# A change to a kernel

A Trainium2 kernel in raw Bass. Each change is traced through the code before it is run; then its result is given, and at the end why.

## The inputs

From the reference program:

~~~python
D_MODEL = 2048
BATCH = 1
SEQ = 256
DEPTH = 1
N_HEADS = 8
N_KV_HEADS = 2
HEAD_DIM = 128
ATTN_WIDTH = N_HEADS * HEAD_DIM
KV_WIDTH = N_KV_HEADS * HEAD_DIM
ROPE_THETA = 500000.0
ROPE_FRACTION = 4
IDX_HEADS = 16
IDX_DIM = 64
TOPK_MAX = 256
Q_BLOCK = 128
POOL_GROUPS = 4
POOL_WINDOWS = (2, 4, 8, 16)
POOL_WIDTH = D_MODEL - ATTN_WIDTH
POOL_GROUP_DIM = POOL_WIDTH // POOL_GROUPS
MIX_WIDTH = ATTN_WIDTH + POOL_WIDTH
N_EXPERT_GROUPS = 4
EXPERTS_PER_GROUP = 8
N_EXPERTS = N_EXPERT_GROUPS * EXPERTS_PER_GROUP
EXPERT_TOPK = 2
D_EXPERT = 512
NORM_EPS = 1e-6
PROJ_SPLITS = (ATTN_WIDTH, KV_WIDTH, KV_WIDTH, IDX_HEADS * IDX_DIM, IDX_DIM, IDX_HEADS, POOL_WIDTH)
PROJ_WIDTH = sum(PROJ_SPLITS)
DEPTH_2 = 2
BLOCK = 128
LRU_WIDTH = 1024
LRU_BLOCKS = 8
LRU_BLOCK_DIM = LRU_WIDTH // LRU_BLOCKS
CONV_WIDTH = 4
LRU_C = 8.0
SWA_Q_HEADS = 16
SWA_KV_HEADS = 2
SWA_HEAD_DIM = 64
SWA_GROUP = SWA_Q_HEADS // SWA_KV_HEADS
SWA_WIDTH = SWA_Q_HEADS * SWA_HEAD_DIM
WINDOW = 128
def setup_inputs(seed=0):
    out = dict(first_inputs(seed))
    for name, value in second_inputs(seed + 1).items():
        if name != "x":
            out[name + "_2"] = value
    return out
def setup_inputs(seed=0):
    import zlib
    import numpy as np
    out = dict(_drawn_inputs(seed))
    spreads = {}
    factors = {'norm1_g': 5.511,
     'q_norm_g': 8.0,
     'k_norm_g': 8.0,
     'pool_scale': 5.719,
     'norm2_g': 3.677,
     'l0_gate_x_b_2': 64.0,
     'l0_gate_a_b_2': 64.0,
     'l0_sinks_2': 7.796,
     'l1_q_norm_2': 8.0,
     'l1_kv_norm_2': 8.0,
     'l1_lambda_q1_2': 21.667,
     'l1_lambda_q2_2': 17.362,
     'l1_subln_2': 36.375,
     'l0_conv_b_2': 3.555}
    for name, (base, spread) in spreads.items():
        noise = np.random.default_rng([zlib.crc32(name.encode()), seed]).standard_normal(out[name].shape)
        drawn = base * np.exp(spread * noise) if base else spread * noise
        out[name] = __import__('jax').numpy.asarray(drawn.astype(out[name].dtype))
    for name, factor in factors.items():
        out[name] = (out[name] * factor).astype(out[name].dtype)
    return out
~~~

## The kernel

This version passes the check below. Parts that the changes do not touch are left out, as marked.

~~~python
from contextlib import ExitStack
import numpy as np
import concourse.bass as bass
from concourse import mybir
ALU = mybir.AluOpType
ACT = mybir.ActivationFunctionType
AX = mybir.AxisListType
F32 = mybir.dt.float32
F32R = mybir.dt.float32r
I32 = mybir.dt.int32
P = 128
D = 2048
S = 256
# ... lines 14 to 51 left out
def constants():
# ... lines 53 to 60 left out
    for n, (head, rd, theta) in enumerate(((128, 32, 500000.0), (64, 16, 500000.0), (64, 64, 10000.0))):
        half = rd // 2
# ... lines 63 to 92 left out
LAST_OUT = ("wc", KD - 1)
HEADS = {"wb": 4, "wc": 5}
SPARE = {("wb", 2): 0, ("wb", 3): 1, ("wc", 2): 0, ("wc", 3): 1, ("wc", 4): 2}
# ... lines 96 to 117 left out
class Order:
# ... lines 119 to 126 left out
        self.halves_of = {}
        self.keys = []
        self.lo_by = []
        self.last_use = {}
        self.acc = []
# ... lines 132 to 136 left out
    def add(self, engine, *step):
        assert step not in self.at[engine], step
        self.steps[engine].append(step)
        self.at[engine][step] = len(self.steps[engine])
# ... lines 141 to 152 left out
    def load(self, n=1, by="dve"):
        for key, h in self.ahead[:n]:
            q = len(self.halves)
            self.halves.append([])
            self.keys.append(key)
            self.halves_of.setdefault(key, []).append(q)
            for unit, part in sources(key, h):
                self.halves[q].append(len(self.pieces))
                self.piece(unit, part, 6 * P if key[0] == "uq" else HALF, by, "lo", q)
            self.add("act", "hi", q)
            self.add(by, "lo", q)
            self.lo_by.append(by)
        del self.ahead[:n]
# ... lines 166 to 184 left out
    def proj(self, x, halves=None, post=None, loads=1, between=None, first=0):
# ... lines 186 to 296 left out
def order_a():
# ... lines 298 to 321 left out
    def scale_first(g):
# ... lines 323 to 325 left out
        for c in range(4 * g, 4 * g + 4):
            o.add("dve", "hl", "x0", c)
    def modulate(g):
        for c in range(4 * g, 4 * g + 5):
# ... lines 330 to 332 left out
            if c > 4 * g:
                o.add("dve", "hl", "x", c - 1)
    o.will_split([("p", n) for n in range(8)])
    for g in range(4):
        b = ADA_FIRST[g]
        for q in range(4):
            if g == 3 and q == 0:
                o.load(2)
# ... lines 341 to 352 left out
            if (g, q) == (3, 1):
                first = o.halves_of["p", 0][0]
                o.add("pe", "part", ("p", 0), 0)
                o.last_use[first] = ("part", ("p", 0), 0)
# ... lines 357 to 363 left out
    o.load(3)
    left = [(b, q) for b in (*ADA_FIRST[4:], *range(8, 24)) for q in range(4)]
    owed = [0.95]
    def between(rate=ADA_RATE[1]):
# ... lines 368 to 372 left out
        while owed[0] >= 1 and left:
            owed[0] -= 1
            b, q = left.pop(0)
# ... lines 376 to 385 left out
    for n in range(8):
        o.proj(("p", n), between=shifts, first=int(n == 0))
# ... lines 388 to 390 left out
    def topk(qt, part):
        o.add("dve", "topk", qt, part)
    def index():
        i = idx.pop(0)
        o.add("pe", "idx", i)
        o.add("act", "evac", ("idx", i))
        o.add("dve", "idx", i)
    def halfway(x):
        calls = [0]
        def step():
# ... lines 401 to 403 left out
            if calls[0] == 1 and x[1]:
                index()
        return step if x[0] == "q" else (lambda: between(ADA_RATE[2])) if x[0] == "qi" else between
    for x, post in rest:
        o.proj(x, post=post, between=halfway(x))
        if x in pool_at:
            o.add("dve", "pool", *pool_at[x])
        if x in pmm_at:
            for dc in range(2):
                item = ("pmm", (pmm_at[x], dc))
                o.add("pe", *item)
                o.acc.append(item)
                o.add("act", "evac", item)
        if x[0] == "q" and x[1]:
            index()
# ... lines 419 to 421 left out
    ada(*left.pop(0))
    index()
    while len(left) % 4:
        ada(*left.pop(0))
    index()
# ... lines 427 to 431 left out
    for n in range(KD):
        o.proj(("wp", n), halves=[o.halves_of["wo", n][0]], post="res", between=after if 0 < n < 14 else None)
# ... lines 434 to 441 left out
        if n == 13:
            o.split_mix("wo", 0)
            while len(left) % 4 or 23 - len(left) // 4 < 19:
                if len(left) % 4 == 0:
                    ada_t(23 - len(left) // 4)
                ada(*left.pop(0))
# ... lines 448 to 454 left out
    o.misc.append(("ssum", "wo"))
    def last():
        between(ADA_RATE[4])
    for n in range(KD):
        o.proj(("wo", n), halves=[o.halves_of["wo", n][1]], post="res", between=last)
# ... lines 460 to 470 left out
    o.add("dve", "ssum", "wo")
    o.add("act", "sqrtn", "wo")
    o.add("dve", "logits")
    for tt in range(NT):
        for q in range(4):
            o.add("pe", "h2t", (tt, q))
            o.acc.append(("h2t", (tt, q)))
# ... lines 478 to 492 left out
def order_bc():
    o = Order()
    rest = [(name, n) for name, lo, hi in (("bs", 0, 4), ("lx", 0, 4), ("bq", 4, 8), ("lx", 4, 8), ("bs", 4, 8), ("lg", 0, 8))
            for n in range(lo, hi)]
    o.will_split([("bq", n) for n in range(4)] + [("bk",), ("bv",)] + rest)
    o.will_split_mix("wb")
    ahead = [("cq", n) for n in range(6)] + [("ckv", n) for n in range(4)] + [("kr", 0)]
    ahead += [(name, n) for name in ("dk", "dq") for n in range(8)]
    ahead += [("dv", n, h) for n in range(4) for h in range(2)]
    ahead += [(name, n) for name in ("dg", "mg") for n in range(8)]
    ahead += [("uq", 4), ("uq", 5), ("uq", 0), ("uq", 1), ("ukv", 0), ("ukv", 1)]
    ahead += [("uq", 2), ("uq", 3)]
# ... lines 505 to 541 stand in the diff
    def lru_gates(p):
        for n in (2 * p, 2 * p + 1):
            o.add("pe", "lgate", n)
            if n % 2:
                o.acc.append(("lgate", n))
            o.add("act", "evac", ("lgate", n))
# ... lines 548 to 556 left out
    gates = [("lx", 3), ("bq", 6), ("lx", 6), ("bs", 5)]
    for x in rest:
        o.proj(x)
        if x in starts:
            o.job(jobs.pop(0))
# ... lines 562 to 565 left out
        if x in gates:
            p = gates.index(x)
# ... lines 568 to 581 left out
    for n in range(KD):
        o.proj(("wb", n), post="res", first=int(n < HEADS["wb"]))
    o.misc.append(("ssum", "cq"))
    for n in range(6):
        o.proj(("cq", n))
        o.lagged.append((2, o.sum_squares, ("cq", n)))
        if n == 1:
            o.add("dve", "ssum", "wb")
            o.add("act", "sqrtn", "wb")
        if n == 2:
            o.add("dve", "rstd", "wb")
    o.drain()
    o.add("dve", "ssum", "cq")
    o.add("act", "sqrtn", "cq")
    o.misc.append(("ssum", "ckv"))
    for n in range(4):
        o.proj(("ckv", n))
# ... lines 599 to 602 left out
    o.add("dve", "ssum", "ckv")
    o.add("act", "sqrtn", "ckv")
    o.add("dve", "ckvn")
    o.misc.append(("rcol2",))
    o.proj(("kr", 0), post="r")
# ... lines 608 to 610 left out
    for x in [(name, n) for name in ("dk", "dq") for n in range(8)]:
        o.proj(x)
        if latent:
            z = latent.pop(0)
            o.add("act", "ch", *z)
            o.add("dve", "cl", *z)
    for n in range(4):
        o.proj(("dv", n))
# ... lines 619 to 628 left out
    for k, x in enumerate([(name, n) for name in ("dg", "mg") for n in range(8)]):
        o.proj(x)
        if k % 2 == 0:
            j = djobs.pop(0)
# ... lines 633 to 639 left out
    def q_up(u):
        for h, c in enumerate((2 * u, 2 * u + 1)):
            o.proj(("qn", c) if c < 8 else ("qr", c - 8), halves=[o.halves_of["uq", u][h]],
                   post=None if c < 8 else "r")
    def kv_up(u):
        for c in (2 * u, 2 * u + 1):
            o.proj(("kn", c), halves=[o.halves_of["ukv", u][0]], loads=c % 2)
        o.proj(("vm", u), halves=[o.halves_of["ukv", u][1]])
# ... lines 648 to 659 left out
    for c in range(4, 8):
        o.proj(("kn", c), halves=[o.halves_of["ukv", c // 2][0]], loads=c % 2)
    o.job(mjobs[2])
    for u in (2, 3):
        o.proj(("vm", u), halves=[o.halves_of["ukv", u][1]])
    o.job(mjobs[3])
    o.mix_head("wc", 0, 1)
    for n in range(KD):
        o.proj(("wc", n), post="res", first=int(n < HEADS["wc"]))
    o.drain()
    o.add("dve", "ssum", "wc")
    o.add("act", "sqrtn", "wc")
    o.add("dve", "rstd", "wc")
    o.add("pe", "rwide")
    for g in range(len(FINAL)):
        o.add("dve", "final", g)
    return o
def chunks_of(m):
    return (8 * (m // 4) + m % 4, 8 * (m // 4) + m % 4 + 4)
A = order_a()
BC = order_bc()
def paired(k, o, p):
    u, lo, _ = o.pieces[p]
    return k == 0 and o.units[u][0] == "ada" and lo == 0 and p % LAND[k] < LAND[k] - 1
def arrivals(k, o):
    at, count, p = [], [0] * LAND[k], 0
    while p < len(o.pieces):
        slot = p % LAND[k]
        count[slot] += 1
        for _ in range(2 if paired(k, o, p) else 1):
# ... lines 690 to 693 left out
def program(nc, t):
    with ExitStack() as ctx:
        def sb(name, shape, dt=F32):
            return ctx.enter_context(nc.sbuf_tensor(name, shape, dt))
        def sem(name):
            return ctx.enter_context(nc.semaphore(name))
# ... lines 700 to 746 left out
        acc = [ctx.enter_context(nc.psum_tensor(f"acc{i}", [P, 512], F32)) for i in range(2)]
        psS = ctx.enter_context(nc.psum_tensor("psS", [P, 4, S], F32))
        psT = ctx.enter_context(nc.psum_tensor("psT", [P, NT, 4, P], F32))
        psO = ctx.enter_context(nc.psum_tensor("psO", [P, 4, P], F32))
        psM = ctx.enter_context(nc.psum_tensor("psM", [P, 512], F32))
        bankS = [psS[:, 0:2, :].rearrange("p a b -> p (a b)"), psS[:, 2:4, :].rearrange("p a b -> p (a b)")]
        bankT = [psT[:, n, :, :].rearrange("p a b -> p (a b)") for n in range(2)]
# ... lines 754 to 761 left out
        moe = {n: sem(n) for n in ("pick_ready", "g_full", "g_copied", "gt_full", "xg_ready", "w_used",
                                   "h_copied", "ht_full", "hs_ready", "silu_done", "at_ready", "oe_ready",
                                   "sct_full", "sct_copied", "scj_ready", "scw_ready", "y_full", "y_added",
# ... lines 765 to 789 left out
        rcol, rq = small[:, 202:204], small[:, 204:206]
# ... lines 791 to 821 left out
        def moe_out(m):
            a = chunks_of(m)[0]
            return X[:, a:a + 5:4, :]
# ... lines 825 to 855 left out
        def _(sp):
            sp.dma_start(col[:, :], t["cols"]).then_inc(table_in, 16)
            sp.dma_start(cst[:, 0:P], t["const"][:, 0:P]).then_inc(table_in, 16)
            def stream(k, o, src, tiles=None):
                for p, (u, lo, floats) in enumerate(o.pieces):
# ... lines 861 to 881 left out
                    if o.units[u] == ("wi", 0) and lo:
                        sp.wait_ge(done[0]["pe"], A.at["pe"][("proj", ("p", 7))])
# ... lines 884 to 887 left out
            for s in early + list(range(4, SLOTS)):
# ... lines 889 to 892 left out
                elif s == 4:
                    sp.wait_ge(done[0]["pe"], max(A.at["pe"][("proj", ("wo", KD - 1))], A.at["pe"][("adaT", 23)]))
# ... lines 895 to 909 left out
                sp.wait_ge(done[1]["dve"], BC.at["dve"][("final", g)])
                sp.dma_start(t["out"][:, c:c + n, :], W(MIX + c, n)).then_inc(out_done, 16)
            sp.wait_ge(out_done, 16 * len(FINAL))
        @block.tensor
        def _(pe):
            def needs(k, engine, o, *step):
# ... lines 916 to 921 stand in the diff
            OE = W(mOE, 2).rearrange("p a s -> p (a s)")
            SJ = W(mSJ, 4)
            SW = W(mSW).rearrange("p a s -> p (a s)").rearrange("p (t c) -> p t c", t=NT)
            H2 = W(mH2, 16).rearrange("p a s -> p (a s)").rearrange("p (t d) -> p t d", t=NT)
            def gather(i):
                pe.wait_ge(moe["pick_ready"], i + 1)
# ... lines 928 to 932 left out
            def gather_t(i):
                pe.wait_ge(moe["g_copied"], i + 1)
                for c in range(4):
                    mm = pe.transpose(bGT[:, P * c:P * c + P], GS[:, P * c:P * c + P], ident)
                mm.then_inc(moe["gt_full"], 1)
            def spread(i):
                pe.wait_ge(moe["scw_ready"], i + 1)
                pe.wait_ge(moe["g_copied"], i + 2)
# ... lines 941 to 949 stand in the diff
                pe.wait_ge(unit_in[k][slot], value)
                return land[k][:, p % LAND[k], :]
            def attention(k, o, kind, j, jobs):
                n = jobs.index(j)
                qt, nk = qt_of(j), keys_of(j)
                q = slice(P * qt, P * qt + P)
                if kind == "S":
# ... lines 957 to 966 left out
                    elif j[0] == "b":
                        _, g, hh, _ = j
                        for c in range(2):
                            for half in range(2):
                                r = slice(64 * half, 64 * half + 64)
                                mm = pe.matmul(psS[:, 2 * half + c, 0:nk], W(bQ + 4 * g + 2 * hh + c)[r, 0, q],
                                               W(bK + g)[r, 0, 0:nk], start=True, stop=True, tile_position=(64 * half, 0))
                    elif j[0] == "d":
                        needs(k, "act", o, "evac", ("dq", 2 * j[1] + 1))
                        needs(k, "pool", o, "rms", ("dk", 2 * j[1] + 1))
                        for c in range(2):
                            for half in range(2):
                                r = slice(64 * half, 64 * half + 64)
                                mm = pe.matmul(psS[:, 2 * half + c, 0:nk], W(cDQ + 2 * j[1] + c)[r, 0, q],
                                               W(cDK + 2 * j[1] + c)[r, 0, 0:nk], start=True, stop=True,
                                               tile_position=(64 * half, 0))
                    else:
                        needs(k, "act", o, "evac", ("kn", 4 * j[1] + 3))
                        needs(k, "dve", o, "rot", ("qr", 3))
                        for c in range(2):
                            for half in range(2):
                                h = 4 * j[1] + 2 * c + half
                                pe.matmul(psS[:, 2 * half + c, 0:nk], W(cQN + h)[:, 0, q], W(cKN + h)[:, 0, 0:nk],
                                          start=True, stop=False)
                            for half in range(2):
                                r = slice(64 * half, 64 * half + 64)
                                mm = pe.matmul(psS[:, 2 * half + c, 0:nk], W(cQR + 2 * j[1] + c)[r, 0, q],
                                               W(cKR)[r, 0, 0:nk], start=False, stop=True, tile_position=(64 * half, 0))
# ... lines 995 to 1021 left out
            def product(k, o, x, i, bank):
                name, n = x if len(x) > 1 else (x[0], 0)
                last = True
                if name in ("qn", "qr"):
                    c = n if name == "qn" else 8 + n
                    q, rows, cols, wide = o.halves_of["uq", c // 2][c % 2], range(6), slice(0, 6 * P), False
                elif name == "kn":
                    q, rows, cols, wide = o.halves_of["ukv", n // 2][0], range(6, 10), slice(512 * (n % 2), 512 * (n % 2) + 512), False
                elif name == "vm":
                    q, rows, cols, wide = o.halves_of["ukv", n][1], range(6, 10), slice(0, HALF), True
                elif name in ("wp", "wo"):
                    h = int(name == "wo")
                    q, rows, cols, wide = o.halves_of["wo", n][h], range(8 - 8 * h, 16 - 8 * h), slice(0, HALF), False
                elif name in PAIRS:
                    q, rows, cols, wide = o.halves_of[(*x, i // 2)][i % 2], range(4 * i, 4 * i + 4), slice(0, HALF), True
                    last = i == 3
                else:
                    q, rows, cols, wide = o.halves_of[x][i], range(8 * i, 8 * i + 8), slice(0, HALF), False
# ... lines 1040 to 1053 left out
                if x == ("bq", 0):
                    order = [c - rows[0] for m in range(4 * i, 4 * i + 4) for c in chunks_of(m)]
                terms = [(a, b, c, kk) for kk in order for a, b, c in ((wh, HH, 0), (wl, HH, 1), (wh, HL, 2))]
                normed = {("p", 0): "x0", ("k", 0): "x", ("bq", 0): "moe", ("cq", 0): "wb"}.get(x)
                for tt in range(NT if wide else 1):
                    for z, (w, h, term, kk) in enumerate(terms):
                        if normed and term == 0:
                            needs(k, "dve", o, "hl", normed, rows[kk])
# ... lines 1062 to 1066 left out
                        if wide:
                            mm = pe.matmul(bank[:, S * tt:S * tt + S], h[rows[kk]][:, P * tt:P * tt + P], w[:, kk, :],
                                           start=(z == 0 and i == 0 and tt == 0), stop=stop, skip_group_check=True)
                        else:
                            mm = pe.matmul(bank[:, 0:S], w[:, kk, :], h[rows[kk]], start=(z == 0 and i == 0), stop=stop)
                mm.then_inc(done[k]["pe"], 1)
            READ = {"adaT": "adaT", "wiT": "wi", "ssx": "ssx", "nrm": "nrm", "rot": "rot", "cum": "place", "ssum": "ssum", "rcol": "rcol", "dn": "dn", "bvT": "bvT", "qss": "qrms", "beforeT": "list", "rcol2": "rcol2"}
            FIRST_SS = (("wb", KD - 1), ("cq", 0), ("ckv", 0))
            LAST = {"cq": 5, "ckv": 3}
            def run(k, o):
# ... lines 1077 to 1079 left out
                def bank_of(step):
                    if step[1] in SPARE:
# ... lines 1082 to 1086 left out
                        return (*bankS, psM[:, :])[SPARE[step[1]]]
                    n = o.acc.index(step)
                    if n >= 2:
                        prev = o.acc[n - 2]
                        x = prev[1] if prev[0] == "proj" else prev
                        needs(k, evac_by(x), o, "evac", x)
                    return acc[n % 2]
                def misc_free(item):
                    n = o.misc.index(item)
# ... lines 1096 to 1098 left out
                for step in o.steps["pe"]:
# ... lines 1100 to 1103 left out
                    if what in ("proj", "part"):
                        x = step[1]
                        i = step[2] if what == "part" else {"v": 3, "dv": 3, "qn": 0, "qr": 0, "kn": 0, "vm": 0, "wp": 0, "wo": 0}.get(x[0], 1)
                        product(k, o, x, i, bank_of(("proj", x)))
                        continue
                    if what == "ada":
# ... lines 1110 to 1112 left out
                        bank = psM[:, :] if b in o.small_bank else bankO
# ... lines 1114 to 1120 left out
                        for c in range(4):
                            mm = pe.matmul(bank[CAP * c:CAP * c + CAP, :], cB[:, 4 * q + c, :], w[c // 2][:, c % 2, :],
                                           start=(q == 0), stop=(q == 3), tile_position=(0, CAP * c))
                    elif what == "adaT":
# ... lines 1125 to 1129 left out
                        bank = psM[:, :] if step[1] in o.small_bank else bankT[1]
                        for c in range(4):
                            mm = pe.transpose(bank[:, P * c:P * c + P], AD[:, P * c:P * c + P], ident)
# ... lines 1133 to 1147 left out
                    elif what == "shiftW":
                        needs(k, "dve", o, "cols")
                        needs(k, "dve", o, "soft", 3)
                        mm = pe.matmul(bankS[0][:, 0:36], ones[:, :], W(36)[:, 0, 0:36], start=True, stop=True)
                    elif what == "logit":
                        n = step[1]
                        if n == 0:
                            misc_free(("ssum", "wo"))
                        needs(k, "dve", o, "res", ("wo", n))
# ... lines 1157 to 1159 left out
                    elif what == "ss" and step[1][0] == "wo":
                        needs(k, "dve", o, "sqsum", step[1])
# ... lines 1162 to 1165 left out
                    elif what == "ss" and step[1][0] == "wc":
                        x = step[1]
                        first = x != LAST_OUT
                        if first:
                            misc_free(("ssum", "wc"))
                            needs(k, "dve", o, "sqsum", x)
# ... lines 1172 to 1175 left out
                        for tt in range(NT):
                            mm = pe.matmul(psM[:, tt:tt + 1], sq[:, P * tt:P * tt + P], ones[:, 0:1],
                                           start=(first and tt == 0), stop=not first, skip_group_check=True)
                    elif what == "rwide":
                        needs(k, "dve", o, "rstd", "wc")
                        for tt in range(NT):
                            mm = pe.matmul(psM[:, P * tt:P * tt + P], ones[:, :], W(dRT)[:, 0, P * tt:P * tt + P], start=True, stop=True)
                    elif what == "ss":
                        x = step[1]
                        if x in FIRST_SS:
                            misc_free(("ssum", x[0]))
                        sq = W((aSQ if k == 0 else dSQ) + x[1] % 2)[:, 0, :]
                        if x[0] in ("wo", "wb"):
                            needs(k, "dve", o, "sqsum", x)
                            sq = W(aSA if k == 0 else dSA)[:, 0, :]
                        else:
                            needs(k, "act", o, "evac", x)
                        mm = pe.matmul(psM[:, 0:S], ones[:, :], sq, start=(x in FIRST_SS), stop=(x[1] == LAST.get(x[0], KD - 1)))
                    elif what == "scat":
                        m = step[1]
                        if m == 0:
                            needs(k, "dve", o, "weigh_out")
# ... lines 1198 to 1206 stand in the diff
                            mm = pe.matmul(psM[:, 0:S], ones[:, :], squares(0)[:, S * half:S * half + S],
                                           start=(half == 0), stop=(half == 1))
                    elif what in ("rcol", "rcol2"):
                        misc_free(step)
                        needs(k, "dve", o, "rstd", "moe" if what == "rcol" else "wb")
                        RT = W(dRT)[:, 0, :]
# ... lines 1213 to 1218 left out
                    elif what == "nrm":
# ... lines 1220 to 1222 left out
                        mm = pe.matmul(psM[:, 0:S], ones[:, :], W(aSQ + nr.index(x) % 2)[:, 0, :], start=True, stop=True)
                    elif what == "rot":
                        x = step[1]
                        n = o.early.index(step) if step in o.early else None
# ... lines 1227 to 1238 left out
                        mm = pe.matmul((bankS[x[1] % 2] if x[0] == "qr" else psM if n is None else bankT[0])[:, 0:S], K(rot_of(x)), rot_chunk(x), start=True, stop=True)
                    elif what == "idx":
# ... lines 1241 to 1243 left out
                        i = idx.index(step[1])
# ... lines 1245 to 1247 left out
                        for half in range(2):
                            r = slice(64 * half, 64 * half + 64)
                            mm = pe.matmul(psS[:, 2 * half, 0:nk], W(aQI + c)[r, 0, P * qt:P * qt + P],
                                           W(aKI)[r, 0, 0:nk], start=True, stop=True, tile_position=(64 * half, 0))
# ... lines 1252 to 1259 left out
                    elif what == "pmm":
# ... lines 1261 to 1264 left out
                        bank = bank_of(step)
                        for c in range(2):
                            mm = pe.matmul(bank[:, 0:S], PW[:, g, c, P * dc:P * dc + P], pooled(g)[:, c, :],
# ... lines 1268 to 1277 left out
                    elif what == "keep_busy":
                        for _ in range(9):
                            mm = pe.matmul(bankS[1][:, 0:S], ones[:, :], X[:, 0, :], start=True, stop=True)
# ... lines 1281 to 1287 left out
                    elif what == "h2t":
                        tt, q = step[1]
                        bank = bank_of(step)
                        needs(k, "dve", o, "res", ("wo", KD - 1))
                        for c in range(4):
                            mm = pe.transpose(bank[:, P * c:P * c + P], X[:, 4 * q + c, P * tt:P * tt + P], ident)
                    elif what == "lgate":
# ... lines 1295 to 1298 left out
                        if n % 2:
                            bank = bank_of(step)
                        else:
                            bank = psM[:, :]
# ... lines 1303 to 1306 left out
                        for g in range(2):
                            mm = pe.matmul(bank[:, S * g:S * g + S], GW[:, g, n, :], W(bY + n)[:, 0, :],
# ... lines 1309 to 1322 left out
            with pe.Fori(0, tiles) as i:
                pe.wait_ge(moe["xg_ready"], i + 1)
                pe.wait_ge(moe["h_copied"], i * 2 + 1)
                for s in range(8):
                    pe.wait_ge(tile_in[s], i * 16 + 16)
                    for c in range(4):
                        k = 4 * (s % 4) + c
                        mm = pe.matmul(bH[s // 4][CAP * c:CAP * c + CAP, :], XG[:, k % 4, k // 4, :],
                                       ring[:, s, 512 * c:512 * c + 512], start=(s % 4 == 0), stop=(s % 4 == 3),
                                       tile_position=(0, CAP * c))
                    mm.then_inc(moe["w_used"], 1)
                    if s == 0:
# ... lines 1335 to 1341 stand in the diff
                pe.wait_ge(moe["at_ready"], i + 1)
                for b in range(2):
                    for c in range(4):
                        mm = pe.transpose(bHT[b][:, P * c:P * c + P], HS[:, b, P * c:P * c + P], ident)
                mm.then_inc(moe["ht_full"], 1)
                spread(i)
# ... lines 1348 to 1358 left out
        def _(act):
# ... lines 1360 to 1364 left out
            def run(k, o):
# ... lines 1366 to 1369 left out
                def needs(engine, *step):
                    act.wait_ge(done[k][engine], o.at[engine][step])
                def evac(x):
                    item = ("proj", x) if ("proj", x) in o.at["pe"] else (*x, 3) if x[0] == "ada" else x
                    bank = None if x[0] in ("ada", "idx") else (*bankS, psM[:, :])[SPARE[x]] if x in SPARE else psM if item not in o.acc else acc[o.acc.index(item) % 2]
# ... lines 1375 to 1380 left out
                    a = bank[:, 0:S] if bank is not None else None
# ... lines 1382 to 1388 left out
                    if name == "kw":
                        for half in range(2):
                            act.activation(W(aKR)[64 * half:64 * half + 64, 0, :], bank[0:64, 0:S], ACT.Copy)
# ... lines 1392 to 1398 left out
                    if name == "dv":
                        needs("dve", "rcol2")
                        for tt in range(NT):
                            ins = act.activation(V_c[:, tt, 2 * n:2 * n + 2, :],
                                                 bank[:, S * tt:S * tt + S].rearrange("p (g d) -> p g d", d=P),
                                                 ACT.Copy, scale=rcol[:, tt:tt + 1])
                        return ins
                    if name in ("v", "vm"):
                        v = V_a if name == "v" else V_c
                        return act.activation(v[:, :, 2 * n:2 * n + 2, :],
                                              bank[:, :].rearrange("p (k g d) -> p k g d", k=NT, d=P), ACT.Copy)
                    if name == "idx":
                        qt, c = n
                        i = idx.index(n)
# ... lines 1413 to 1421 left out
                    if name in ("wp", "wo", "wb", "wc"):
                        if n >= 2:
                            needs("dve", "res", (name, n - 2))
                        elif name == "wp":
                            needs("dve", "idx", idx[-1])
                        elif name == "wo":
                            needs("dve", "res", ("wp", n + KD - 2))
# ... lines 1429 to 1432 left out
                    if name == "h2t":
                        tt, q = n
                        H2 = W(mH2, 16).rearrange("p a s -> p (a s)").rearrange("p (t d) -> p t d", t=NT)
                        return act.activation(H2[:, tt, 512 * q:512 * q + 512], bank[:, :], ACT.Copy)
                    if name == "bq":
# ... lines 1438 to 1444 left out
                    if name in ("bs", "dg"):
                        if name == "dg" and n == 0:
                            needs("pe", "proj", ("wb", KD - 1))
# ... lines 1448 to 1450 left out
                    if name == "lgate":
# ... lines 1452 to 1454 left out
                        return act.activation(W(bGR + n % 2)[:, 0, :], bank[:, S:2 * S], ACT.Sigmoid, bias=C("ga_b", n, 1))
                    if name in ("cq", "ckv"):
                        if n >= 2:
                            needs("pe", "ss", (name, n - 2))
                        elif name == "cq":
                            needs("dve", "sqsum", ("wb", KD - 2 + n))
# ... lines 1461 to 1467 left out
                for step in o.steps["act"]:
# ... lines 1469 to 1480 left out
                    elif what == "hi":
                        q = step[1]
                        if q >= PARTS:
                            needs("pe", *o.last_use[q - PARTS])
# ... lines 1485 to 1490 left out
                    elif what == "hh":
# ... lines 1492 to 1499 left out
                        else:
                            needs("dve", "res", (name, 4 * (c // 8) + c % 4 if name == "moe" else c))
                            if name == "wb" and c == 0:
                                needs("pe", "proj", ("lg", 7))
                            ins = act.activation(HHs[k][:, c, :], X[:, c, :], ACT.Copy,
                                                 scale=C("gain0" if name == "moe" else "gain1", c, 1))
                    elif what == "sqm":
                        m = step[1]
                        needs("dve", "res", ("moe", m))
                        if m == 7:
                            act.activation(small[:, 201:202], ones[:, 0:1], ACT.Sqrt)
                        ins = act.activation(squares(m).rearrange("p (a s) -> p a s", s=S), moe_out(m), ACT.Square)
# ... lines 1512 to 1514 left out
                    elif what == "mh":
# ... lines 1516 to 1519 left out
                        else:
                            needs("pe", "proj", ("q", 7) if name == "wo" else ("mg", 7))
# ... lines 1522 to 1629 left out
            def copy_gather(i, first=False):
# ... lines 1631 to 1635 left out
                act.activation(GS, acc[0][:, :], ACT.Copy).then_inc(moe["g_copied"], 1)
# ... lines 1637 to 1639 left out
            with act.Fori(0, tiles) as i:
                for b in range(2):
# ... lines 1642 to 1644 left out
                    act.activation(HS[:, b, :], bankS[b], ACT.Copy).then_inc(moe["h_copied"], 1)
# ... lines 1646 to 1650 left out
                act.activation(ST, acc[0][:, 0:S], ACT.Copy).then_inc(moe["sct_copied"], 1)
# ... lines 1652 to 1654 left out
        def _(dve):
# ... lines 1656 to 1679 left out
            def run(k, o):
# ... lines 1681 to 1685 left out
                def needs(engine, *step):
                    dve.wait_ge(done[k][engine], o.at[engine][step])
# ... lines 1688 to 1741 left out
                def attention_out(j):
                    n, qt = jobs.index(j), qt_of(j)
# ... lines 1744 to 1747 left out
                    if j[0] == "b":
                        for half in range(2):
                            r = slice(64 * half, 64 * half + 64)
                            mix = W(MIX + 8 + 4 * j[1] + 2 * j[2], 2)[r, :, q]
                            ins = dve.tensor_tensor(mix, psO[r, 2 * half:2 * half + 2, :], mix, ALU.mult)
# ... lines 1753 to 1759 left out
                for step in o.steps["dve"]:
# ... lines 1761 to 1783 left out
                    elif what == "hl":
# ... lines 1785 to 1807 left out
                    elif what == "adaT":
# ... lines 1809 to 1811 left out
                        then(dve.tensor_reduce(a, (psM[:, :] if b in o.small_bank else bankT[1]).rearrange("p (c r m) -> p c r m", c=4, m=CAP)[:, :, :, 0],
# ... lines 1813 to 1825 left out
                    elif what == "shiftW":
                        needs("pe", "shiftW")
                        ins = dve.tensor_copy(shw, bankS[0][:, 0:36])
                    elif what == "bvT":
                        needs("pe", "bvT")
                        for tt in range(NT):
                            v = psM[:, P * tt:P * tt + P].rearrange("p (g d) -> p g d", g=2)
                            ins = dve.tensor_scalar(V_b[:, tt, :, :].rearrange("p g (r d) -> p g r d", r=2),
                                                    v[:, :, None, :].to_broadcast([P, 2, 2, 64]), rcol[:, tt:tt + 1], None, ALU.mult)
# ... lines 1835 to 1849 left out
                    elif what == "rot":
# ... lines 1851 to 1854 left out
                        if step in o.early and not o.early.index(step):
                            dve.wait_ge(rest_in, 16)
                        turned = bankS[x[1] % 2] if x[0] == "qr" else bankT[0] if step in o.early else psM
# ... lines 1858 to 1866 left out
                    elif what == "idx":
# ... lines 1868 to 1871 left out
                        for h in range(2):
                            at = 16 * qt + 2 * c + h
                            ins = dve.scalar_tensor_tensor(out=sc, in0=W(aRL + 2 * (idx.index(step[1]) % 2) + h)[:, 0, 0:nk],
# ... lines 1875 to 1877 left out
                    elif what == "topk":
                        _, qt, part = step
                        nk = P * (qt + 1)
                        wk, causal = W(aWK + qt)[:, 0, 0:nk], K("causal", S * qt, nk)
                        if part == 0:
                            then(dve.tensor_tensor(wk, W(aSC + qt)[:, 0, 0:nk], causal, ALU.add))
                        for r in range(2):
# ... lines 1885 to 1887 left out
                            if r == 0 or part == 3:
                                then(ins)
                        if part == 3:
# ... lines 1891 to 1899 left out
                    elif what == "pool":
                        _, g, part = step
# ... lines 1902 to 1904 left out
                        if part == 0:
# ... lines 1906 to 1924 left out
                        ins = softmax_head(step[1])
                    elif what == "scale":
                        ins = softmax_tail(step[1])
                    elif what == "out":
                        ins = attention_out(step[1])
                    elif what == "res":
# ... lines 1931 to 1937 stand in the diff
                            ins = dve.tensor_tensor(X[:, n, :], X[:, n, :], tm, ALU.add)
                    elif what == "sqsum":
                        x = step[1]
                        if x[0] == "moe":
                            needs("act", "sqm", x[1])
                            ins = dve.tensor_tensor(squares(0), squares(0), squares(x[1]), ALU.add)
# ... lines 1944 to 1947 left out
                    elif what == "ssum":
                        name = step[1]
                        width = {"cq": 768, "ckv": 512}.get(name, D)
                        needs("pe", *(("ssm",) if name == "moe" else ("ss", (name, width // P - 1))))
# ... lines 1952 to 1963 left out
                    elif what == "weigh_out":
                        dve.wait_ge(moe["w_used"], tiles * SLOTS + SLOTS)
                        ins = dve.tensor_tensor(OE, bankO, GB, ALU.mult)
# ... lines 1967 to 1970 left out
                    elif what in ("rcol", "rcol2"):
                        needs("pe", what)
                        dve.tensor_copy(rcol, psM[:, 0:2])
                        ins = dve.tensor_scalar(rq, psM[:, 0:2], 64 ** -0.5, None, ALU.mult)
                    elif what == "evac":
                        x = step[1]
                        name, n = x if len(x) > 1 else (x[0], 0)
                        needs("pe", "proj", x)
                        bank = acc[o.acc.index(("proj", x)) % 2]
                        if name == "p":
                            ins = dve.tensor_tensor(pooled(n // 2)[:, n % 2, :], bank[:, 0:S], RT, ALU.mult)
# ... lines 1982 to 1984 left out
                        if name == "wc":
                            ins = dve.tensor_tensor(X[:, n, :], X[:, n, :], bank[:, 0:S], ALU.add)
# ... lines 1987 to 1989 left out
                        for g in range(2):
                            r = slice(64 * g, 64 * g + 64)
                            for half in range(2):
                                ins = dve.tensor_tensor(W(bK + g)[64 * half:64 * half + 64, 0, :], bank[r, 0:S], RT[r, :], ALU.mult)
                    elif what == "rstd":
                        needs("act", "sqrtn", step[1])
# ... lines 1996 to 2015 left out
                    elif what in ("cqn", "ckvn"):
                        name = what[:-1]
                        needs("act", "sqrtn", name)
# ... lines 2019 to 2025 left out
                    elif what == "logits":
                        needs("act", "sqrtn", "wo")
# ... lines 2028 to 2080 left out
                    elif what == "clear" and step[1] == 0:
# ... lines 2082 to 2087 left out
                        dve.memset(SJ[:, 2:4, :], 0.0).then_inc(moe["y_added"], 2)
                        ins = dve.memset(SL1, 0.0)
                    elif what == "clear":
                        dve.memset(SJ[:, 0:2, :], 0.0).then_inc(moe["scj_ready"], 1)
# ... lines 2092 to 2177 left out
            OE = W(mOE, 2).rearrange("p a s -> p (a s)")
            ST = W(mST).rearrange("p a s -> p (a s)")
            XG = W(mXG, 2).rearrange("p a s -> p (a s)").rearrange("p (c n m) -> p c n m", c=4, m=CAP)
            SJ = W(mSJ, 4)
            SW = W(mSW).rearrange("p a s -> p (a s)").rearrange("p (t c) -> p t c", t=NT)
            ybank = [psM[:, :], acc[1][:, :]]
# ... lines 2184 to 2194 left out
            def add_out(m, i):
                dve.wait_ge(moe["y_full"], i * 8 + m + 1)
# ... lines 2197 to 2211 left out
            with dve.Fori(0, tiles) as i:
                dve.wait_ge(moe["w_used"], i * SLOTS + SLOTS)
                dve.tensor_tensor(OE, bankO, GB, ALU.mult).then_inc(moe["oe_ready"], 1)
# ... lines 2215 to 2237 left out
            def needs(engine, *step):
                pool.wait_ge(done[1][engine], BC.at[engine][step])
# ... lines 2240 to 2354 left out
~~~

## The check

Each version is built for the chip and then run in the instruction-level simulator with its race detector on. The run must end, and the outputs must be finite and agree with the reference within bounds. A version can fail by a data race, a semaphore race, a deadlock, NaN or inf, wrong values, a read of memory that it has not written, or a refusal by the build. The simulator fills memory that was never written with NaN and refuses most reads of bytes that still belong to an earlier tile.

## Change 1, to the kernel above

~~~diff
--- before.py
+++ after.py
@@ -505,37 +505,45 @@
     o.will_split(ahead)
     o.ahead += [(("ukv", n), h) for h in range(2) for n in (2, 3)]
     o.will_split_mix("wc")
-    o.load(4, by="pool")
+    o.load(3, by="pool")
     o.add("dve", "weigh_out")
     for m in range(8):
         o.add("pe", "scat", m)
         for c in chunks_of(m):
             o.add("act", "hh", "moe", c)
-    for m in range(8):
-        o.add("act", "sqm", m)
-    split = [c for m in range(8) for c in chunks_of(m)]
+        if m == 2:
+            o.load(1, by="pool")
     for m in range(8):
         o.add("dve", "res", ("moe", m))
-        if m > 1:
-            o.add("dve", "hl", "moe", split.pop(0))
-    for c in split:
+        if m:
+            for c in chunks_of(m - 1):
+                o.add("dve", "hl", "moe", c)
+    for c in chunks_of(7):
         o.add("dve", "hl", "moe", c)
     o.misc += [("ssum", "moe"), ("rcol",)]
-    for n in range(4):
-        o.proj(("bq", n))
+    for n in range(2):
+        o.add("pe", "part", ("bq", n), 0)
+        o.last_use[o.halves_of["bq", n][0]] = ("part", ("bq", n), 0)
         if n == 0:
-            for m in range(1, 8):
-                o.add("dve", "sqsum", ("moe", m))
-        if n == 1:
-            o.add("pe", "ssm")
-            o.add("dve", "ssum", "moe")
-            o.add("act", "sqrtn", "moe")
-        if n == 2:
-            o.add("dve", "rstd", "moe")
-        if n == 3:
-            o.add("pe", "rcol")
-            o.add("dve", "rcol")
+            o.load()
+    o.proj(("bq", 0), first=1)
+    o.proj(("bq", 1), first=1, loads=2)
+    for m in range(4):
+        o.add("act", "sqm", m)
+        if m:
+            o.add("dve", "sqsum", ("moe", m))
+    o.proj(("bq", 2))
+    for m in range(4, 8):
+        o.add("act", "sqm", m)
+        o.add("dve", "sqsum", ("moe", m))
+    o.proj(("bq", 3))
+    o.add("pe", "ssm")
+    o.add("dve", "ssum", "moe")
+    o.add("act", "sqrtn", "moe")
+    o.add("dve", "rstd", "moe")
     o.proj(("bk",))
+    o.add("pe", "rcol")
+    o.add("dve", "rcol")
     o.proj(("bv",))
     o.lagged.append((1, o.turn_values, ("bv",)))
     jobs = [("b", g, hh, qt) for g in range(2) for hh in range(2) for qt in range(2)]
@@ -916,6 +924,7 @@
                 pe.wait_ge(done[k][engine], o.at[engine][step])
             bG, bGT, bH, bHT, bW2, bY2 = acc[0][:, :], acc[1][:, :], bankS, bankT, bankO, psM[:, :]
             ybank = [bY2, bGT]
+            ybanks = [bY2, bGT, *bankS, *bankT]
             GS = W(mGS, 2).rearrange("p a s -> p (a s)")
             XG = W(mXG, 2).rearrange("p a s -> p (a s)").rearrange("p (c n m) -> p c n m", c=4, m=CAP)
             HS = W(mHS, 4).rearrange("p (b a) s -> p b (a s)", b=2)
@@ -941,9 +950,9 @@
                 for tt in range(NT):
                     mm = pe.transpose(bG[:, P * tt:P * tt + P], SW[:, tt, :], ident)
                 mm.then_inc(moe["sct_full"], 1)
-            def scatter(m):
+            def scatter(m, banks):
                 c, half = m % 4, m // 4
-                return pe.matmul(ybank[m % 2], OE[:, P * c:P * c + P], SJ[:, 2 * half:2 * half + 2, :],
+                return pe.matmul(banks[m % len(banks)], OE[:, P * c:P * c + P], SJ[:, 2 * half:2 * half + 2, :],
                                  start=True, stop=True)
             def landed(k, o, p):
                 slot, value = ARRIVAL[k][p]
@@ -1198,9 +1207,9 @@
                             pe.wait_ge(moe["scj_ready"], tiles + 1)
                             pe.wait_ge(moe["y_added"], tiles * 8 + 2)
                             pe.wait_ge(moe["xg_ready"], tiles + 1)
-                        if m > 1:
-                            needs(k, "dve", o, "res", ("moe", m - 2))
-                        mm = scatter(m)
+                        if m >= len(ybanks):
+                            needs(k, "dve", o, "res", ("moe", m - len(ybanks)))
+                        mm = scatter(m, ybanks)
                     elif what == "ssm":
                         needs(k, "dve", o, "sqsum", ("moe", 7))
                         for half in range(2):
@@ -1335,7 +1344,7 @@
                         pe.wait_ge(moe["oe_ready"], i + 1)
                         pe.wait_ge(moe["scj_ready"], i + 1)
                     pe.wait_ge(moe["y_added"], i * 8 + s + 1)
-                    scatter(s).then_inc(moe["y_full"], 1)
+                    scatter(s, ybank).then_inc(moe["y_full"], 1)
                 pe.wait_ge(moe["sct_copied"], i + 1)
                 gather(i + 1).then_inc(moe["g_full"], 1)
                 pe.wait_ge(moe["h_copied"], i * 2 + 3)
@@ -1931,7 +1940,8 @@
                         name, n = step[1]
                         if name == "moe":
                             needs("pe", "scat", n)
-                            ins = dve.tensor_tensor(moe_out(n), ybank[n % 2].rearrange("p (a s) -> p a s", a=2), moe_out(n), ALU.add)
+                            bank = (psM[:, :], acc[1][:, :], *bankS, *bankT)[n % 6]
+                            ins = dve.tensor_tensor(moe_out(n), bank.rearrange("p (a s) -> p a s", a=2), moe_out(n), ALU.add)
                         else:
                             needs("act", "evac", step[1])
                             tm = W((aTM if k == 0 else dTM) + n % 2)[:, 0, :]
~~~

### Trace

1. The diff, in order.
 - `order_bc` head: `load(4)` becomes `load(3)`, plus `load(1)` after the `hh` steps of m = 2. The `sqm` steps move later. The `res`/`hl` interleave now gives `hl` of m-1 after `res` m.
 - `order_bc` bq: two `part` steps, ("bq",0) and ("bq",1) with i = 0, come before either `proj`. The `sqsum`, `ssm`, `rstd` and `rcol` steps move later.
 - PE: `ybanks` = psM, acc[1], bankS[0], bankS[1], bankT[0], bankT[1]. `scatter` takes a bank list.
 - PE `scat`: waits on `res` m-6 instead of m-2.
 - Expert loop: `scatter(s, ybank)`, the same two banks as before.
 - DVE `res` for moe: reads entry n % 6 of the same six-bank order.

2. Scatter banks. m = 0..5 go to psM, acc[1], S0, S1, T0, T1. m = 6 goes to psM and m = 7 to acc[1]. `if m >= len(ybanks)` makes m = 6 wait for `res` 0 and m = 7 wait for `res` 1. The DVE tuple has the same order with `% 6`, so `res` 7 reads acc[1] and `res` 6 reads psM. Writer and reader agree. The shape is one bank of 512 floats, viewed as [P, 2, 256], as for the old banks.

3. Do bankS and bankT still have readers from the expert loop when scat 2..5 write them? bankS is bH, copied by ACT into HS with `h_copied` increments. The PE then transposes HS into bHT, so it is past `h_copied`. The end of each tile also waits `h_copied` at i*2+3. bankT is bHT. The second product into bankO needs the transposed activations, whose evacuation reads bankT. `weigh_out` waits `w_used` at tiles*SLOTS+SLOTS, and scat 0 needs `weigh_out`. The exact hs_ready wait is in lines left out, but the dataflow puts it ahead of the last w_used. No fault is visible here.

4. Loop scatter: `scatter(s, ybank)` gives `banks[s % 2]`, identical to the old expression. It is unaffected.

5. Loads. Taking each bq key as two halves in order, `load(3)` creates q = 0, 1 (bq 0) and q = 2 (bq 1, half 0), and the later `load(1)` creates q = 3 (bq 1, half 1). `part` on bq 1 thus uses q = 2, whose ACT `hi` step stands before all `hh` steps and whose `lo` step is on Pool. After part 0, `o.load()` creates q = 4. Its `hi` waits `last_use[q - PARTS]`; `last_use` for the first half of bq 0 is set to the part step just before, so the key exists. PARTS is not printed, so the ring depth is not checked further.

6. Part steps and acc banks. `bank_of(("proj", x))` looks up `o.acc`. The `proj` calls register bq 0 then bq 1, so n = 0 gives acc[0] and n = 1 gives acc[1]. The wait is only `if n >= 2: ... needs(k, evac_by(x), o, "evac", x)`. For n = 0 and 1 there is none.
 acc[0] is clear of scat: its earlier use was the gather and ST copy, ahead of the `scj_ready` tiles+1 wait. acc[1] is the bank of scat 1 and scat 7.

7. Question: what makes part ("bq",1) wait until DVE `res` 7 has read acc[1]? Start with part ("bq",0), i = 0. `order` is built from `range(4 * i, 4 * i + 4)`, that is m = 0..3, with chunks (0,4), (1,5), (2,6), (3,7). With `normed` = "moe", each term 0 needs DVE `hl` of its chunk. The last one needed is chunk 7, from m = 3.
 The new DVE list runs: res 0; res 1, hl 0, 4; res 2, hl 1, 5; res 3, hl 2, 6; res 4, hl 3, 7; res 5, hl 8, 12; res 6, hl 9, 13; res 7, hl 10, 14; hl 11, 15. Passing `hl` 7 therefore shows `res` 0..4 done and nothing about `res` 5, 6 or 7.

8. Next on PE is part ("bq",1). `normed` is looked up by x, and the dictionary has only ("bq",0), so ("bq",1) has no `hl` waits. Its HH and HL rows 0..7 are ready through part 0. Its weight half q = 2 comes from ACT `hi` and Pool `lo`, neither of which waits for `res` 7. Its first matmul has z = 0, i = 0, hence `start=True` into acc[1] columns 0..255.
 PE order alone puts it after scat 7, but it says nothing about the DVE reader of scat 7's result.

9. Could an earlier PE wait cover it? Scat 7 waits `res` 1 and scat 6 waits `res` 0. Part 0 reaches only `res` 4 by step 7. In the old order the whole of `proj` bq 0 came first, including its i = 1 half with chunks 8..15. Those needed `hl` 15, which stood after `res` 7, so acc[1] was drained before bq 1. The early part moves ahead of that cover.
 Lines 1040 to 1053 and 1062 to 1066 of `product`, and 1100 to 1103 of the PE loop, are not printed; no printed line gives the missing wait.

10. The timing is close too. After `hl` 7 the PE has at most the last terms of part 0 left, while the DVE has res 5, two hl, res 6, two hl and then res 7. The Trainium skill's PSUM page says TensorE writing and VectorE reading the same bank and quadrant at once is a collision that the hardware does not arbitrate. A `start` matmul finishing before `res` 7 would also replace columns 0..255 of the scatter result.

11. Remaining moves. `ssm` writes psM after `sqsum` 7, which needs `sqm` 7, which needs `res` 7; scat 6 in psM is read by then. `sqm` 0 stands before `sqsum` 1, and m = 4..7 follow in order. `rstd` precedes `proj` bk, whose DVE evacuation multiplies by RT. `rcol` follows bk and precedes bv's turn, which reads `rcol`. In the old order bq 0's evacuation already stood before `sqrtn` on ACT, so it cannot need `rstd`; the bq branch itself is not printed. No cycle shows among the printed waits: `hl`, `res` and `scat` depend on nothing from the bq parts.

12. Forecast: the fault met first is acc[1], written by part ("bq",1) with no order against DVE `res` ("moe",7) still to read it. The missing edge exists on every schedule, so a race detector should report it before any value comparison. The unprinted product lines are the only reservation.

Verdict before the run: it fails with a data race (chance of passing: 10 in 100).

### Result

The version failed with a data race.

~~~text
PsumBankConflict: PSUM bank conflict (core 0): DVE READ(acc1) and the earlier PE WRITE(acc1) both use PSUM bank 1, partitions 0-31, and nothing orders them: the earlier instruction is PE instruction #5439 and engine DVE is only synchronized with PE instructions through #5391.
Prior Instruction I-4980 :  PE Matmult out=[dt.float32@acc1_set:[[512, 128], [1, 256]]] in=[dt.float32r@HL1_56_set+1792:[[4096, 128], [1, 256]], dt.float32r@WH1_50_set+2944:[[4096, 128], [1, 128]]] start_tensor_calc=False stop_tensor_calc=False tile_size=(128, 128) tile_position=(0, 0)  update:S[pe_done1]++1
Current Instruction I-16785 : DVE TensorTensor wait:S[pe_done1]>=8 out=[dt.float32@X_set+2816:[[4096, 128], [1024, 2], [1, 256]]] in=[dt.float32@acc1_set:[[512, 128], [1, 512]], dt.float32@X_set+2816:[[4096, 128], [1024, 2], [1, 256]]] op=AluOpType.add  update:S[dve_done1]++1
~~~

## Trying a fix

Steps 7 to 9 found this. The DVE read is `res` ("moe", 7), X offset 2816, waiting `pe_done1` >= 8; the earlier PE write #5439 to acc1 is part ("bq", 1), while DVE is synchronized only through #5391. Scatter 7 must use a bank other than acc[1].

~~~diff
--- before.py
+++ after.py
@@ -925,5 +925,5 @@
             bG, bGT, bH, bHT, bW2, bY2 = acc[0][:, :], acc[1][:, :], bankS, bankT, bankO, psM[:, :]
             ybank = [bY2, bGT]
-            ybanks = [bY2, bGT, *bankS, *bankT]
+            ybanks = [bY2, bankS[0], bGT, bankS[1], *bankT]
             GS = W(mGS, 2).rearrange("p a s -> p (a s)")
             XG = W(mXG, 2).rearrange("p a s -> p (a s)").rearrange("p (c n m) -> p c n m", c=4, m=CAP)
@@ -1941,5 +1941,5 @@
                         if name == "moe":
                             needs("pe", "scat", n)
-                            bank = (psM[:, :], acc[1][:, :], *bankS, *bankT)[n % 6]
+                            bank = (psM[:, :], bankS[0], acc[1][:, :], bankS[1], *bankT)[n % 6]
                             ins = dve.tensor_tensor(moe_out(n), bank.rearrange("p (a s) -> p a s", a=2), moe_out(n), ALU.add)
                         else:
~~~

Only scatter 2 now uses acc[1]. Part ("bq", 0) waits for `hl` 7, which stands after `res` 2 on DVE, so part ("bq", 1) is ordered behind that read without a new wait. Scatters 1 and 7 share bankS[0], guarded by `res` 1; the second half of ("bq", 0) needs `hl` 15, after `res` 7, before later users. The moved `sqm` steps and left-out load code could still hide a second fault. Chance of passing: 80 in 100.

The patched version passed the check.

The pass bears out the forecast; the patched version was not run on a chip. The patch cures the fault and keeps six banks, the early parts and the waits of scat 6 and 7 unchanged. Two wordings go too far. "Scatter 7 must use a bank other than acc[1]": a wait for `res` 7 before part ("bq", 1) would also order it. "Only scatter 2 now uses acc[1]": `scatter(s, ybank)` in the expert loop still does for odd `s`.

## Why change 1 failed

Two engines that use one PSUM bank and quadrant must be ordered; the message and the Trainium skill's PSUM page both rest on this. Before the change, `proj` ("bq", 0) supplied the order through its waits for `hl`: even its first half needed `hl` 7, which then stood after `res` 7 on DVE. A chip is exposed to a collision, and the `start=True` write could also replace unread scatter sums.

The trace in hindsight. The forecast was right. Steps 7 and 8 decided it, and they hold against the printed lines. The message's weight offset 2944 = 23·128 is row 23, the eighth row of half q = 2, as step 5 had it.

One detail is misplaced, without effect on the forecast. Step 3 puts the `h_copied` wait at i*2+3 at the end of the tile, but the code has it before the transposes of HS and `spread(i)`.

Step 9's reservation about unprinted `product` lines is settled: the message finds no order. Step 3 on the expert banks, step 6 on the earlier use of acc[0], and step 11 on bq's evacuation rested partly on left-out lines; the patched version leaves the steps before and after the scatters in the same order and passes. The trace named no second fault, and the run showed none.

To carry over. When part of a product is moved ahead of the rest, list which accesses by other engines each remaining wait still proves finished, and compare that with the last such access to every PSUM bank the moved matmuls write, above all where the bank helper adds no wait for its first two users.
